# A change to a kernel

A Trainium2 kernel in raw Bass. Each change is traced through the code before it is run; then its result is given, and at the end why.

## The inputs

From the reference program:

~~~python
D_MODEL = 1024
BATCH = 1
SEQ = 512
DEPTH = 1
GLA_HEADS = 4
GLA_QK = D_MODEL // 2
GLA_V = D_MODEL
GLA_DK = GLA_QK // GLA_HEADS
GLA_DV = GLA_V // GLA_HEADS
GLA_LOWRANK = 16
GLA_LOGIT_NORM = 16.0
HGRN_EXPAND = 128
HGRN_HEADS = D_MODEL // HGRN_EXPAND
HGRN_K = D_MODEL
HGRN_V = D_MODEL
HGRN_DV = HGRN_V // HGRN_HEADS
D_FF = ((8 * D_MODEL // 3 + 255) // 256) * 256
CONV_W = 3
CHUNK = 64
EPS = 1e-6
IN_SIZES = (GLA_QK, GLA_QK, GLA_V, GLA_V, GLA_LOWRANK,
            HGRN_K, HGRN_K, HGRN_V, HGRN_V, D_MODEL, D_MODEL)
D_IN = sum(IN_SIZES)
kernel_name = "hybrid_gla_hgrn2_convffn_adaln"
_drawn_inputs = setup_inputs
def setup_inputs(seed: int = 0) -> dict:
    key = jax.random.key(seed)
    ks = jax.random.split(key, 20)
    def nrm(k, shape, scale):
        return jax.random.normal(k, shape, jnp.float32) * scale
    return {
        "x": nrm(ks[0], (BATCH, SEQ, D_MODEL), 1.0),
        "c": nrm(ks[1], (BATCH, D_MODEL), 1.0),
        "w_ada": nrm(ks[2], (DEPTH, D_MODEL, 6 * D_MODEL), 0.5 * D_MODEL ** -0.5),
        "b_ada": nrm(ks[3], (DEPTH, 6 * D_MODEL), 0.02),
        "norm_mix_w": 1.0 + nrm(ks[4], (DEPTH, D_MODEL), 0.02),
        "w_in": nrm(ks[5], (DEPTH, D_MODEL, D_IN), D_MODEL ** -0.5),
        "w_gk2": nrm(ks[6], (DEPTH, GLA_LOWRANK, GLA_QK), GLA_LOWRANK ** -0.5),
        "b_gk2": nrm(ks[7], (DEPTH, GLA_QK), 0.1),
        "gla_norm_w": 1.0 + nrm(ks[8], (DEPTH, GLA_DV), 0.02),
        "hgrn_lb": nrm(ks[9], (DEPTH + 1, HGRN_K), 0.1),
        "hgrn_norm_w": 1.0 + nrm(ks[10], (DEPTH, HGRN_DV), 0.02),
        "w_out": nrm(ks[11], (DEPTH, D_MODEL, D_MODEL), D_MODEL ** -0.5),
        "norm_ffn_w": 1.0 + nrm(ks[12], (DEPTH, D_MODEL), 0.02),
        "w_up": nrm(ks[13], (DEPTH, D_MODEL, 2 * D_FF), D_MODEL ** -0.5),
        "conv_w": nrm(ks[14], (DEPTH, CONV_W, 2 * D_FF), CONV_W ** -0.5),
        "conv_b": nrm(ks[15], (DEPTH, 2 * D_FF), 0.02),
        "w_down": nrm(ks[16], (DEPTH, D_FF, D_MODEL), D_FF ** -0.5),
        "final_norm_w": 1.0 + nrm(ks[17], (D_MODEL,), 0.02),
    }
def setup_inputs(seed=0):
    import zlib
    import numpy as np
    out = dict(_drawn_inputs(seed))
    spreads = {}
    factors = {'b_ada': 2.736,
     'norm_mix_w': 8.0,
     'w_gk2': 2.728,
     'b_gk2': 8.0,
     'gla_norm_w': 27.145,
     'hgrn_lb': 8.0,
     'hgrn_norm_w': 22.985,
     'norm_ffn_w': 22.748,
     'conv_b': 21.99,
     'final_norm_w': 8.503}
    for name, (base, spread) in spreads.items():
        noise = np.random.default_rng([zlib.crc32(name.encode()), seed]).standard_normal(out[name].shape)
        drawn = base * np.exp(spread * noise) if base else spread * noise
        out[name] = __import__('jax').numpy.asarray(drawn.astype(out[name].dtype))
    for name, factor in factors.items():
        out[name] = (out[name] * factor).astype(out[name].dtype)
    return out
~~~

## The kernel

This version passes the check below. Parts that the changes do not touch are left out, as marked.

~~~python
from contextlib import ExitStack
import concourse.bass as bass
from concourse import mybir
F32 = mybir.dt.float32
F32R = mybir.dt.float32r
BF16 = mybir.dt.bfloat16
U32 = mybir.dt.uint32
ALU = mybir.AluOpType
ACT = mybir.ActivationFunctionType
P = 128
D = 1024
T = 512
KT = D // P
TT = T // P
CHUNK = 64
NCH = T // CHUNK
GROUPS = 4
D_FF = 2816
FT = D_FF // P
GLA_QK, GLA_V, LOWRANK = 512, 1024, 16
GLA_DV = GLA_V // GROUPS
HGRN_DV = 128
LOGIT_NORM = 16.0
SCALE2 = 1.0 / 128
EPS = 1e-6
GQ, GK, GV, GG = 0, GLA_QK, 2 * GLA_QK, 2 * GLA_QK + GLA_V
GLR = GG + GLA_V
HQ = GLR + LOWRANK
HF, HI, HG, MA, MB = (HQ + i * D for i in range(1, 6))
UNITS = [(GV, 256), (GV + P, 256), (HI, 256), (HI + P, 256), (GQ, P), (GK, P),
# ... lines 31 to 33 left out
NU = len(UNITS)
U_MIX = 1
U_OUT = U_MIX + GROUPS * NU
U_UP = U_OUT + KT
U_DOWN = U_UP + 2 * FT
U_END = U_DOWN + FT
RING, RAW = 6, 3
AHEAD = 4
BY_DVE = (8, 9, 10, 12, 14, 16)
B_PROJ, B_MISC, B_STATE, B_O = 0, 2, 4, 6
V_BANKS = (1, 0, 4, 5)
OUT_BANKS = (0, 1, 4, 5)
MISC_Z = 2
MISC_T = (2, 3, 2)
MISC_S = (3, 2, 3)
MISC_SS = (3, 2, 3)
V_BADA, V_NMIX, V_NFFN, V_CONVB, V_LB, V_BGK = 0, 48, 56, 64, 108, 124
V_TAP0, V_TAP1, V_C, V_GNW, V_HNW, V_TAP2 = 128, 172, 216, 224, 226, 256
def slot(u):
    return (u + 5) % RING
def raw_slot(u):
    return (u + 2) % RAW
def raw_count(u):
    return u // RAW + 1
def taken_counts(n):
    if n in BY_DVE:
        return True, BY_DVE.index(n) + 1
    return False, len([m for m in range(n + 1) if m not in BY_DVE])
N_DVE = len(BY_DVE)
N_ACT = NU - N_DVE
def build(nc, x, c, w_ada, b_ada, norm_mix_w, w_in, w_gk2, b_gk2, gla_norm_w, hgrn_lb, hgrn_norm_w,
          w_out, norm_ffn_w, w_up, conv_w, conv_b, w_down, final_norm_w, out):
    ctx = ExitStack()
    with ctx:
        def sem(name):
            return ctx.enter_context(nc.semaphore(name))
        def sbuf(stack):
            def alloc(name, shape, dt=F32):
                return stack.enter_context(nc.sbuf_tensor(name, shape, dt))
            return alloc
# ... lines 74 to 145 left out
        xT_dram = nc.dram_tensor("xT_saved_dram", [P, KT, T], F32, kind="Internal").ap()
        ps = ctx.enter_context(nc.psum_tensor("ps", [P, 8, T], F32))
# ... lines 148 to 244 left out
        def unit_view(w):
            return w[0].rearrange("(k p) c -> p k c", p=P)
        win_v, wout_v, wup_v, wada_v = map(unit_view, (w_in, w_out, w_up, w_ada))
        wdown_v = w_down[0].rearrange("(f p) n -> f p n", p=P)
        def prod_wait(eng, g, n):
            m = n - 2
            gg = g
            if m < 0:
                m, gg = m + NU, g - 1
            dve, k = taken_counts(m)
            if dve:
                eng.wait_ge(taken_dve, gg * N_DVE + k)
            else:
                eng.wait_ge(taken_act, gg * N_ACT + k + 1)
        block = ctx.enter_context(nc.Block())
        @block.sync
        def _(sp):
            sp.wait_ge(rows_zero, 1)
            def row(dst, src, n):
                sp.dma_start(rows[dst % P:dst % P + n, dst // P, :], src).then_inc(rows_in, 16)
# ... lines 265 to 275 left out
            def ada0_load(q, k):
                if q:
                    sp.wait_ge(ada0_used, k + 1)
                sp.dma_start(ada_w0[:, k].rearrange("p (a d) -> p a d", a=2),
                             wada_v[:, k, 0:2 * D].rearrange("p (a d) -> p a d", a=2)[:, :, q * T:(q + 1) * T]
                             ).then_inc(ada0_in[k], 16)
            def first_load(u):
                if u >= RAW:
                    sp.wait_ge(lo_made, u - RAW + 1)
                c0 = UNITS[u - U_MIX][0] if u else GLR
                sp.dma_start(raw[:, raw_slot(u)], win_v[:, :, c0:c0 + P]).then_inc(raw_in[raw_slot(u)], 16)
            first_load(0)
# ... lines 288 to 296 left out
            def load(u, src, free):
                sp.wait_ge(lo_made, free)
                sp.dma_start(raw[:, raw_slot(u)], src).then_inc(raw_in[raw_slot(u)], 16)
            def group_loads(g, first):
                for n in range(NU):
                    c0, step = UNITS[n]
                    u = U_MIX + n
                    if not (first and u < 5):
                        load(u, win_v[:, :, bass.ds(g * step + c0, P)], g * NU + u - RAW + 1)
                    if 5 <= n < 13:
                        m = n - 5
                        if not (first and m < 2):
                            sp.wait_ge(ada_used, g * 8 + m - 1)
                        elif m == 0:
# ... lines 311 to 346 left out
        def _(pool):
# ... lines 348 to 363 left out
            for k in range(KT):
                pool.wait_ge(xT_made_dve if k % 2 else xT_made_act, k // 2 + 1)
                pool.tensor_tensor(xn[:, k], xT[:, k], rb[:], ALU.mult).then_inc(xn_made, 1)
            pool.wait_ge(xT_out, 16)
            pool.wait_ge(proj_done, 1)
            pool.memset(sT[:], 0.0).then_inc(mask_made, 1)
            def times_q(g, h, q):
                s = h % 2
                pool.wait_ge(exp_made, g * 15 + 5 * h + 4)
                pool.tensor_tensor(qs[:, s], qs[:, s], q, ALU.mult).then_inc(qq_made, 1)
                pool.wait_ge(exp_made, g * 15 + 5 * h + 5)
                pool.tensor_tensor(qe[:, s], qe[:, s], q, ALU.mult).then_inc(qq_made, 1)
            def gate_mul(g, w):
                pool.wait_ge(taken_dve, g * N_DVE + taken_counts(10 + 2 * w)[1])
                pool.wait_ge(taken_act, g * N_ACT + taken_counts(11 + 2 * w)[1] + 1)
                pool.tensor_tensor(gate[:, w], gate[:, w], gmul[:], ALU.mult).then_inc(gated, 1)
            def gated_y(g, w):
                pool.wait_ge(gated, g * 4 + w + 1)
                pool.wait_ge(normed, g * 4 + w + 1)
                pool.tensor_tensor(gate[:, w], gate[:, w], oe[:, w % 2], ALU.mult).then_inc(y_made, 1)
            def merge(g, w):
                pool.wait_ge(y_made, g * 4 + w + 1)
                pool.tensor_tensor(merged[:, bass.ds(g * 2 + (w - 2), 1), :].rearrange("p a t -> p (a t)"),
                                   gate[:, w - 2], gate[:, w], ALU.add).then_inc(merged_made, 1)
# ... lines 388 to 416 left out
        def _(act):
            def split_hi(u, count, free):
                act.wait_ge(raw_in[raw_slot(u)], count)
                if free is not None:
                    act.wait_ge(proj_done, free)
                act.activation(w_hi[:, slot(u)].rearrange("p k c -> p (k c)"),
                               raw[:, raw_slot(u)].rearrange("p k c -> p (k c)"), ACT.Copy).then_inc(hi_made, 1)
            def split_hi_g(g, n):
                u = U_MIX + n
                free = u - 5
                if 6 <= n < 10:
                    free = U_MIX + 4
                split_hi(u, (g * (NU // RAW) + raw_count(u)) * 16, g * NU + free)
# ... lines 430 to 463 left out
            def exps(g, h, inv):
                s = h % 2
                act.wait_ge(d_made, g * 6 + 2 * h + 2)
                if h == 2:
                    act.wait_ge(o_done, g * 4 + 2)
                act.activation(kp[:, s], d_last[:, s], ACT.Exp, scale=-inv).then_inc(exp_made, 1)
                act.activation(decay[:, h], bcum[:, s, CHUNK - 1::CHUNK], ACT.Exp, scale=inv).then_inc(exp_made, 1)
                act.activation(ks[:, s], d_ref[:, s], ACT.Exp, scale=-inv).then_inc(exp_made, 1)
                act.activation(qs[:, s], d_ref[:, s], ACT.Exp, scale=inv).then_inc(exp_made, 1)
                act.activation(qe[:, s], bcum[:, s], ACT.Exp, scale=inv).then_inc(exp_made, 1)
            def take_kT(g, h, u_free):
                act.wait_ge(turned, g * 3 + h + 1)
                act.wait_ge(u_done, g * 4 + u_free)
                act.activation(kT[:].rearrange("p t c -> p (t c)"), ps[:, MISC_T[h]], ACT.Copy).then_inc(kT_made, 1)
            def take_o(g, w, nw):
                act.wait_ge(o_done, g * 4 + w + 1)
                act.wait_ge(y_made, g * 4 + max(w - 1, 0))
                act.wait_ge(ss_done, g * 3 + w // 2)
                act.activation(sq[:, w % 2], ps[:, B_O + w % 2], ACT.Square).then_inc(sq_made, 1)
                act.activation(oe[:, w % 2], ps[:, B_O + w % 2], ACT.Copy, scale=nw).then_inc(o_taken, 1)
            def root(g, i, bank, dv):
                act.wait_ge(ss_done, g * 3 + i + 1)
                act.wait_ge(normed, g * 4 + (0, 2, 3)[i])
                act.activation(rn[:], ps[:, bank], ACT.Ln, bias=eps_c, scale=SCALE2 / dv).then_inc(ss_taken, 1)
                act.wait_ge(ss_taken, g * 3 + i + 1)
                act.activation(rn[:], rn[:], ACT.Exp, scale=-0.5).then_inc(rn_made, 1)
            act.wait_ge(xT_out, 16)
            def group(g, first):
                for n in range(NU):
                    if n == 0 and not first or n == 1 or n >= 5:
                        split_hi_g(g, n + AHEAD)
                    if n == 4:
# ... lines 496 to 501 left out
                    act.wait_ge(proj_done, g * NU + n + 2)
                    bank = ps[:, V_BANKS[n] if first and n < 4 else B_PROJ + (U_MIX + n) % 2]
                    if n < 4:
                        act.activation(v[:, n], bank, ACT.Copy).then_inc(taken_act, 1)
# ... lines 506 to 510 left out
                    if n in (6, 7):
                        i = n - 6
                        if i == 0:
                            act.wait_ge(la_made, g + 1)
                            act.wait_ge(scan_made, g * 3 + 1)
                        else:
                            act.wait_ge(kk_made, g * 6 + 2)
                        act.activation(lg[:, i], bank, ACT.Sigmoid).then_inc(sig_made, 1)
# ... lines 519 to 566 left out
            def split_u(u):
                split_hi(u, 16 * raw_count(u), u - 5)
# ... lines 569 to 575 left out
            for j in range(KT):
# ... lines 577 to 579 left out
                if j >= 3:
                    act.wait_ge(sq2_summed, j - 2)
                act.activation(n_tmp[:, j % 2] if j else rn2[:], hres[:, j], ACT.Square).then_inc(sq2_made, 1)
                act.wait_ge(a_ffn_made, 1)
                act.activation(prod[:, KT + j], hres[:, j], ACT.Copy, scale=a_ffn[:, j:j + 1]).then_inc(ha_made, 1)
# ... lines 585 to 594 left out
            def conv_unit(r, m):
                u = U_UP + m
                if not (isinstance(r, int) and m < 2):
                    split_hi(u + AHEAD, (r * 2 + raw_count(u + AHEAD)) * 16, r * 6 + u + AHEAD - 5)
                ch = r * 3 + (m // 2) + (m % 2) * FT
                act.wait_ge(proj_done, r * 6 + u + 1)
                act.activation(conv[:, m], ps[:, m], ACT.Identity, bias=vecs[:, bass.ds(ch + V_CONVB, 1)],
                               scale=vecs[:, bass.ds(ch + V_TAP2, 1)]).then_inc(conv_a, 1)
            def silu_unit(r, m):
                act.wait_ge(conv_made, r * 6 + m + 1)
                act.activation(conv[:, m], conv[:, m], ACT.Silu).then_inc(gate_made, 1)
# ... lines 606 to 617 left out
                u = U_UP + 42 + m
                split_hi(u + AHEAD, 16 * raw_count(u + AHEAD), u + AHEAD - 5)
                act.wait_ge(proj_done, u + 1)
                ch = 21 + m * FT
                act.activation(conv[:, m], ps[:, m], ACT.Identity, bias=vecs[:, V_CONVB + ch:V_CONVB + ch + 1],
                               scale=vecs[:, V_TAP2 + ch:V_TAP2 + ch + 1]).then_inc(conv_a, 1)
            act.wait_ge(conv_made, 43)
            act.activation(conv[:, 0], conv[:, 0], ACT.Silu).then_inc(gate_made, 1)
            def prod_hi(r, f, free):
                act.wait_ge(prod_made, r * 6 + f + 1)
                act.wait_ge(proj_done, free)
                act.activation(h_hi[:, f % 6], prod[:, bass.ds(r * 6 + f, 1), :].rearrange("p a t -> p (a t)"),
                               ACT.Copy).then_inc(p_hi_made, 1)
            for f in range(AHEAD):
                prod_hi(0, f, U_DOWN)
            with act.Fori(0, 3) as r:
                for m in range(6):
                    u = U_DOWN + m + AHEAD
                    split_hi(u, (r * 2 + raw_count(u)) * 16, r * 6 + u - 5)
                    prod_hi(r, m + AHEAD, r * 6 + max(u - 5, U_DOWN))
            act.activation(cols[:, 62:63], one_c, ACT.Sqrt).then_inc(start_act, 1)
            for t in range(TT):
                for half in range(2):
                    act.wait_ge(fin_step, 4 * t + 2 * half + 2)
                    act.activation(prod[:, half], hres_tok[:, t, half * T:(half + 1) * T], ACT.Square,
                                   accum_out=fss[:, 2 * t + half:2 * t + half + 1]).then_inc(fsq_made, 1)
                act.wait_ge(frs_made, 2 * t + 2)
                act.activation(frs[:, t:t + 1], frs[:, t:t + 1], ACT.Sqrt, scale=float(D)).then_inc(fsq_made, 1)
        @block.vector
        def _(dve):
            def split_lo(u, count):
                dve.wait_ge(hi_made, count)
                dve.tensor_tensor(w_lo[:, slot(u)].rearrange("p k c -> p (k c)"),
                                  raw[:, raw_slot(u)].rearrange("p k c -> p (k c)"),
                                  w_hi[:, slot(u)].rearrange("p k c -> p (k c)").bitcast(F32),
                                  ALU.subtract).then_inc(lo_made, 1)
            dve.memset(rows[:], 0.0).then_inc(rows_zero, 1)
            dve.memset(cols[:, 0:1], EPS).then_inc(cols_made, 1)
            dve.memset(cols[:, 1:2], 1.0).then_inc(cols_made, 1)
            dve.memset(qscale, float(SCALE2) ** 0.5).then_inc(cols_made, 1)
            for i in range(3):
                dve.wait_ge(vecs_turned, 3)
                dve.tensor_copy(vecs[:, i * P:(i + 1) * P], ps[:, 0, i * P:(i + 1) * P]).then_inc(vecs_made, 1)
            dve.wait_ge(vecs_made, 3)
            l0, l1 = vecs[:, V_LB:V_LB + 8], vecs[:, V_LB + 8:V_LB + 16]
            dve.tensor_tensor(lbt[:, 0], l0, l1, ALU.max).then_inc(start_dve, 1)
            dve.wait_ge(start_dve, 1)
            dve.tensor_tensor(lbt[:, 1], l0, lbt[:, 0], ALU.subtract).then_inc(start_dve, 1)
            dve.tensor_tensor(lbt[:, 2], l1, lbt[:, 0], ALU.subtract).then_inc(start_dve, 1)
            dve.wait_ge(cols_made, 3)
            dve.tensor_scalar(gnw, vecs[:, V_GNW:V_GNW + 2], qscale, None, ALU.mult).then_inc(start_dve, 1)
            dve.tensor_scalar(hnw, vecs[:, V_HNW:V_HNW + 1], qscale, None, ALU.mult).then_inc(start_dve, 1)
            dve.wait_ge(start_act, 2)
            dve.tensor_tensor(c_act, c_act, vecs[:, V_C:V_C + 8], ALU.mult).then_inc(start_dve, 1)
            dve.wait_ge(start_dve, 6)
            def ada0_rows(q, k):
                dve.wait_ge(ada0_in[k], 16 * (q + 1))
                if k == 0:
                    ins = dve.tensor_scalar(ada_acc0[:, q], ada_w0[:, 0], c_act[:, 0:1], None, ALU.mult)
                else:
                    dve.wait_ge(ada0_used, q * KT + k)
                    ins = dve.scalar_tensor_tensor(out=ada_acc0[:, q], in0=ada_w0[:, k], scalar=c_act[:, k:k + 1],
                                                   in1=ada_acc0[:, q], op0=ALU.mult, op1=ALU.add)
                ins.then_inc(ada0_used, 1)
            def ada0_finish(q):
                def half(ap):
                    return ap.rearrange("p (a b) -> p a b", b=8)[:, :, 4 * q:4 * q + 4]
                dve.wait_ge(ada0_summed, q + 1)
                dve.tensor_tensor(half(ada[:, 0:16]), ps[:, 7, 8 * q:8 * q + 8].rearrange("p (a b) -> p a b", b=4),
                                  half(vecs[:, V_BADA:V_BADA + 16]), ALU.add).then_inc(ada0_made, 1)
                dve.wait_ge(ada0_made, 2 * q + 1)
                dve.scalar_tensor_tensor(out=a_mix[:, 4 * q:4 * q + 4], in0=ada[:, 8 + 4 * q:12 + 4 * q], scalar=1.0,
                                         in1=vecs[:, V_NMIX + 4 * q:V_NMIX + 4 * q + 4],
                                         op0=ALU.add, op1=ALU.mult).then_inc(ada0_made, 1)
                dve.wait_ge(ada0_made, 2 * q + 2)
            def h_rest(k):
                dve.wait_ge(h_tmp_made, k + 1)
                dve.tensor_tensor(h_lo[:, k], h_tmp[:, k % 2], h_hi[:, k].bitcast(F32), ALU.subtract
                                  ).then_inc(h_lo_made, 1)
            for k in range(KT):
                ada0_rows(0, k)
                if k < 4:
                    j = 2 * k + 1
                    dve.wait_ge(x_turned, j + 1)
                    dve.tensor_copy(xT[:, j], ps[:, 2 + j % 4]).then_inc(xT_made_dve, 1)
                if k == 3:
                    dve.wait_ge(start_act, 6)
                    dve.tensor_scalar(rst, ssq, 1.0 / D, EPS, ALU.mult, ALU.add).then_inc(start_dve, 1)
                    dve.wait_ge(start_dve, 7)
                    dve.reciprocal(rst, rst).then_inc(start_dve, 1)
                if k in (3, 4, 5):
                    split_lo(k - 3, k - 2)
                if k == 5:
                    dve.wait_ge(start_act, 7)
                    for t in range(TT):
                        dve.tensor_scalar(h_tmp[:, 1, t * P:(t + 1) * P], ident[:], rst[:, t:t + 1], None,
                                          ALU.mult).then_inc(rdiag_made, 1)
            split_lo(3, 4)
            split_lo(4, 5)
            ada0_finish(0)
            rows_after = (1, 2, 2, 3)
            done = 0
            for k in range(4):
                h_rest(k)
                for _ in range(rows_after[k]):
                    ada0_rows(1, done)
                    done += 1
            ada0_finish(1)
            for k in range(4, KT):
                h_rest(k)
            split_lo(U_MIX + AHEAD, U_MIX + AHEAD + 1)
            dve.wait_ge(start_act, 8)
            dve.tensor_tensor(lbt[:, 3], lbt[:, 1], lbt[:, 2], ALU.add).then_inc(start_dve, 1)
            dve.wait_ge(start_dve, 9)
            dve.reciprocal(lbt[:, 4], lbt[:, 3]).then_inc(start_dve, 1)
            dve.wait_ge(start_dve, 10)
            dve.tensor_tensor(lb, lbt[:, 1], lbt[:, 4], ALU.mult).then_inc(start_dve, 1)
            dve.wait_ge(start_dve, 11)
            dve.tensor_scalar(omlb, lb, -1.0, 1.0, ALU.mult, ALU.add).then_inc(start_dve, 1)
            dve.wait_ge(gk2_in, 16)
            def decays(g, h, b):
                b3 = bcum[:, b].rearrange("p (c t) -> p c t", t=CHUNK)
                if h:
                    dve.wait_ge(ln_made, g * 2 + h)
                dve.wait_ge(exp_made, g * 15 + (0, 0, 5)[h])
                src = lg[:, max(h - 1, 0)]
                dve.tensor_tensor_scan(bcum[:, b], scan_mask[:], src, 0.0, ALU.mult, ALU.add).then_inc(scan_made, 1)
                dve.wait_ge(scan_made, g * 3 + h + 1)
                for dst, at in ((d_last, CHUNK - 1), (d_ref, CHUNK // 2 - 1)):
                    dve.tensor_tensor(dst[:, b].rearrange("p (c t) -> p c t", t=CHUNK), b3,
                                      b3[:, :, at:at + 1].to_broadcast([P, NCH, CHUNK]),
                                      ALU.subtract).then_inc(d_made, 1)
            def times_k(g, h):
                s = h % 2
                for i, e in enumerate((kp, ks)):
                    dve.wait_ge(exp_made, g * 15 + 5 * h + (1, 3)[i])
                    if h == 0:
                        ins = dve.tensor_tensor(e[:, s], e[:, s], key[:, 1], ALU.mult)
                    else:
                        ins = dve.scalar_tensor_tensor(out=e[:, s], in0=key[:, h - 1],
                                                       scalar=omlb[:, bass.ds(g * 2 + (h - 1), 1)], in1=e[:, s],
                                                       op0=ALU.mult, op1=ALU.mult)
                    ins.then_inc(kk_made, 1)
            def mask_scores(g, h):
                dve.wait_ge(scored, g * 3 + h + 1)
                dve.wait_ge(o_done, g * 4 + (0, 2, 3)[h])
                dve.memset(cols[:, 63:64], 0.0)
                dve.copy_predicated(sT[:], causal[:].bitcast(U32).unsqueeze(1).to_broadcast([P, TT, P]),
                                    ps[:, MISC_S[h]].rearrange("p (t i) -> p t i", i=P)).then_inc(sT_made, 1)
            def states(g, w, h):
                dve.wait_ge(o_done, g * 4 + w)
                for i in range(NCH - 1):
                    if i == 0:
                        dve.wait_ge(u_done, g * 4 + w + 1)
                    u = ps[:, B_STATE + i % 2, (i // 2) * P:(i // 2 + 1) * P]
                    if i == 0:
                        ins = dve.tensor_copy(state[:, 0], u)
                    else:
                        dve.wait_ge(state_made, g * 28 + 7 * w + i)
                        ins = dve.scalar_tensor_tensor(out=state[:, i], in0=state[:, i - 1],
                                                       scalar=decay[:, h, i:i + 1], in1=u,
                                                       op0=ALU.mult, op1=ALU.add)
                    ins.then_inc(state_made, 1)
            def silu(g, n, buf):
                dve.wait_ge(sig_made, g * 8 + (3, 4, 5, 6, 7, 8)[BY_DVE.index(n)])
                dve.tensor_tensor(buf, ps[:, B_PROJ + (U_MIX + n) % 2], buf, ALU.mult).then_inc(taken_dve, 1)
            def ada_rows(g, m):
                dve.wait_ge(ada_in[m % 2], (g * 4 + m // 2 + 1) * 16)
                if m == 0:
                    dve.wait_ge(ada_summed, g)
                    ins = dve.tensor_scalar(ada_acc[:], ada_w[:, 0], c_act[:, 0:1], None, ALU.mult)
                else:
                    dve.wait_ge(ada_used, g * KT + m)
                    ins = dve.scalar_tensor_tensor(out=ada_acc[:], in0=ada_w[:, m % 2], scalar=c_act[:, m:m + 1],
                                                   in1=ada_acc[:], op0=ALU.mult, op1=ALU.add)
                ins.then_inc(ada_used, 1)
            def norm(g, w, i):
                dve.wait_ge(rn_made, g * 3 + i + 1)
                dve.wait_ge(o_taken, g * 4 + w + 1)
                dve.tensor_tensor(oe[:, w % 2], oe[:, w % 2], rn[:], ALU.mult).then_inc(normed, 1)
            def gla_decays(g):
                dve.wait_ge(z_done, g + 1)
                dve.tensor_scalar(lg[:, 0], ps[:, MISC_Z], vecs[:, bass.ds(g + V_BGK, 1)], None, ALU.add
                                  ).then_inc(z_made, 1)
                dve.wait_ge(soft_step, g * 3 + 3)
                dve.scalar_tensor_tensor(out=lg[:, 0], in0=lg[:, 0], scalar=0.0, in1=lg[:, 1],
                                         op0=ALU.min, op1=ALU.subtract).then_inc(la_made, 1)
                dve.wait_ge(la_made, g + 1)
                decays(g, 0, 0)
            def group(g, first):
                if not first:
                    dve.wait_ge(z_done, g)
                dve.tensor_copy(gk2[0:LOWRANK, 0:P], gk2[32:32 + LOWRANK, bass.ds(g * P, P)]).then_inc(gk2_made, 1)
                if first:
                    dve.wait_ge(xT_out, 16)
                    dve.wait_ge(mask_made, 6)
                for n in range(NU):
                    ms = [n + AHEAD] if (n == 0 and not first or n == 1 or n >= 5) else ([6, 7, 8] if n == 4 else [])
                    for m in ms:
                        split_lo(U_MIX + m, g * NU + U_MIX + m + 1)
                    if n == (0 if first else 3):
                        gla_decays(g)
                    if 1 <= n < 9:
                        ada_rows(g, n - 1)
                    if n == 5:
                        dve.wait_ge(taken_act, g * N_ACT + taken_counts(5)[1] + 1)
                        times_k(g, 0)
                    if n == 6:
                        mask_scores(g, 0)
                    if n == 8:
                        silu(g, 8, qry[:, 0])
                        states(g, 0, 0)
                    if n == 9:
                        silu(g, 9, qry[:, 1])
                        decays(g, 1, 1)
                        states(g, 1, 0)
                        decays(g, 2, 0)
                    if n == 10:
                        times_k(g, 1)
                        silu(g, 10, gate[:, 0])
                    if n == 11:
                        times_k(g, 2)
                        mask_scores(g, 1)
                    if n == 12:
                        silu(g, 12, gate[:, 1])
                        states(g, 2, 1)
                    if n == 13:
                        norm(g, 0, 0)
                        norm(g, 1, 0)
                    if n == 14:
                        mask_scores(g, 2)
                        silu(g, 14, gate[:, 2])
                        states(g, 3, 2)
                    if n == 16:
                        silu(g, 16, gate[:, 3])
                        norm(g, 2, 1)
                    if n == 17:
                        dve.wait_ge(ada_summed, g + 1)
                        dve.tensor_tensor(ada[:, bass.ds(g * 8 + 16, 8)], ps[:, B_STATE + 1, 3 * P:3 * P + 8],
                                          vecs[:, bass.ds(g * 8 + V_BADA + 16, 8)], ALU.add).then_inc(ada_made, 1)
                        norm(g, 3, 2)
            group(0, True)
            with dve.Fori(1, GROUPS) as g:
                group(g, False)
            for k in range(KT):
                if k == 6:
                    split_lo(U_OUT + 4, U_OUT + 5)
                    split_lo(U_OUT + 5, U_OUT + 6)
                dve.wait_ge(m_hi_made, k + 1)
                dve.tensor_tensor(h_lo[:, k], merged[:, k], h_hi[:, k].bitcast(F32), ALU.subtract).then_inc(m_lo_made, 1)
            dve.wait_ge(ada_made, GROUPS)
            dve.scalar_tensor_tensor(out=a_ffn, in0=ada[:, 32:40], scalar=1.0, in1=vecs[:, V_NFFN:V_NFFN + 8],
                                     op0=ALU.add, op1=ALU.mult).then_inc(a_ffn_made, 1)
            dve.wait_ge(const_made, 3)
            dve.wait_ge(m_lo_made, KT)
            for j in range(KT):
                dve.tensor_scalar(prod[:, j // 4, (j % 4) * P:(j % 4 + 1) * P], ident[:], ada[:, 40 + j:41 + j], None,
                                  ALU.mult).then_inc(diag_made, 1)
            dve.wait_ge(xT_back, 16)
            for j in range(KT):
                if j >= 2:
                    split_lo(U_OUT + j + AHEAD, U_OUT + j + AHEAD + 1)
                dve.wait_ge(proj_done, U_OUT + max(j, 3) + 1)
                dve.scalar_tensor_tensor(out=hres[:, j], in0=ps[:, OUT_BANKS[j % 4]],
                                         scalar=ada[:, 16 + j:17 + j], in1=hres[:, j],
                                         op0=ALU.mult, op1=ALU.add).then_inc(hres_made, 1)
                if j:
                    dve.wait_ge(sq2_made, j + 1)
                    if j >= 2:
                        dve.wait_ge(sq2_summed, j - 1)
                    dve.tensor_tensor(rn2[:], rn2[:], n_tmp[:, j % 2], ALU.add).then_inc(sq2_summed, 1)
            dve.wait_ge(gf_done, 1)
            dve.tensor_copy(gf_b[:].rearrange("p (a b) -> p a b", a=2), ps[:, B_O:B_O + 2]).then_inc(gf_made, 1)
            def take_token_major(t):
                dve.wait_ge(ht_done, t + 1)
                dve.tensor_copy(hres_tok[:, t].rearrange("p (a b) -> p a b", a=2),
                                ps[:, B_O - 2 * (t % 2):B_O - 2 * (t % 2) + 2]).then_inc(ht_made, 1)
            for t in range(TT - 1):
                take_token_major(t)
            dve.wait_ge(rn2_step, 2)
            dve.wait_ge(ha_made, KT)
            for k in range(KT):
                if k >= 2:
                    dve.wait_ge(n_hi_made, k - 1)
                dve.tensor_tensor(n_tmp[:, k % 2], prod[:, KT + k], rn2[:], ALU.mult).then_inc(n_made, 1)
                dve.wait_ge(n_made, k + 1)
                dve.wait_ge(n_hi_made, k + 1)
                dve.scalar_tensor_tensor(out=h_lo[:, k], in0=n_tmp[:, k % 2], scalar=ada[:, 24 + k:25 + k],
                                         in1=h_hi[:, k].bitcast(F32), op0=ALU.add, op1=ALU.subtract
                                         ).then_inc(n_lo_made, 1)
                if k == 0:
                    take_token_major(TT - 1)
            split_lo(U_UP + 4, U_UP + 5)
            split_lo(U_UP + 5, U_UP + 6)
            def taps(r, m, b, end):
                ch = r * 3 + (m // 2) + (m % 2) * FT if end is None else end + (m % 2) * FT
                dve.wait_ge(conv_a, r * 6 + b + 1)
                dve.scalar_tensor_tensor(out=conv[:, m, 1:T], in0=ps[:, m, 0:T - 1],
                                         scalar=vecs[:, bass.ds(ch + V_TAP1, 1)], in1=conv[:, m, 1:T],
                                         op0=ALU.mult, op1=ALU.add).then_inc(conv_b_, 1)
                dve.wait_ge(conv_b_, r * 6 + b + 1)
                dve.scalar_tensor_tensor(out=conv[:, m, 2:T], in0=ps[:, m, 0:T - 2],
                                         scalar=vecs[:, bass.ds(ch + V_TAP0, 1)], in1=conv[:, m, 2:T],
                                         op0=ALU.mult, op1=ALU.add).then_inc(conv_made, 1)
            def up_round(r, first):
                for m in range(6):
                    u = U_UP + m + AHEAD
                    if not (first and m < 2):
                        split_lo(u, r * 6 + u + 1)
                    taps(r, m, m, None)
            up_round(0, True)
            with dve.Fori(1, 7) as r:
                up_round(r, False)
            for m in range(2):
                u = U_UP + 42 + m + AHEAD
                split_lo(u, u + 1)
                taps(0, m, 42 + m, 21)
            def prod_lo(r, f):
                dve.wait_ge(p_hi_made, r * 6 + f + 1)
                dve.tensor_tensor(h_lo[:, f % 6], prod[:, bass.ds(r * 6 + f, 1), :].rearrange("p a t -> p (a t)"),
                                  h_hi[:, f % 6].bitcast(F32), ALU.subtract).then_inc(p_lo_made, 1)
            for f in range(AHEAD):
                prod_lo(0, f)
            with dve.Fori(0, 3) as r:
                for m in range(6):
                    u = U_DOWN + m + AHEAD
                    split_lo(u, r * 6 + u + 1)
                    prod_lo(r, m + AHEAD)
            dve.wait_ge(gf_made, 1)
            dve.wait_ge(fw_in, 16)
            dve.wait_ge(ht_made, TT)
            for t in range(TT):
                for half in range(2):
                    d = slice(half * T, (half + 1) * T)
                    y = prod[:, 2 + half]
                    i = 4 * t + 2 * half
                    dve.wait_ge(y_done, 2 * t + half + 1)
                    dve.tensor_tensor(y, ps[:, 2 * t + half], gf_b[:, d], ALU.mult).then_inc(fin_step, 1)
                    dve.wait_ge(fin_step, i + 1)
                    dve.tensor_tensor(hres_tok[:, t, d], hres_tok[:, t, d], y, ALU.add).then_inc(fin_step, 1)
                dve.wait_ge(fsq_made, 3 * t + 2)
                dve.tensor_scalar(frs[:, t:t + 1], fss[:, 2 * t:2 * t + 1], fss[:, 2 * t + 1:2 * t + 2], EPS * D,
                                  ALU.add, ALU.add).then_inc(frs_made, 1)
                dve.wait_ge(frs_made, 2 * t + 1)
                dve.reciprocal(frs[:, t:t + 1], frs[:, t:t + 1]).then_inc(frs_made, 1)
                dve.wait_ge(fsq_made, 3 * t + 3)
                for half in range(2):
                    d = slice(half * T, (half + 1) * T)
                    dve.scalar_tensor_tensor(out=hres_tok[:, t, d], in0=hres_tok[:, t, d], scalar=frs[:, t:t + 1],
                                             in1=fw_b[:, d], op0=ALU.mult, op1=ALU.mult).then_inc(fin_made, 1)
        @block.tensor
        def _(pe):
            def three(dst, pairs, start=True, stop=True):
                n = len(pairs)
                for i, ((a_hi, a_lo), (b_hi, b_lo)) in enumerate(pairs):
                    pe.matmul(dst, a_hi, b_hi, start=start and i == 0, stop=False)
                    pe.matmul(dst, a_hi, b_lo, start=False, stop=False)
                    last = pe.matmul(dst, a_lo, b_hi, start=False, stop=stop and i == n - 1)
                return last
            def unit(u, bank):
                s = slot(u)
                return three(ps[:, bank], [((w_hi[:, s, k], w_lo[:, s, k]), (h_hi[:, k], h_lo[:, k]))
                                           for k in range(KT)])
            pe.wait_ge(rows_in, 16 * 11)
            pe.wait_ge(const_made, 3)
            for i in range(3):
                pe.transpose(ps[:, 0, i * P:(i + 1) * P], rows[:, i], ident[:]).then_inc(vecs_turned, 1)
            pe.wait_ge(x_in, 16)
            for k in range(KT):
                if k >= 4:
                    pe.wait_ge(xT_made_dve if k % 2 else xT_made_act, (k - 4) // 2 + 1)
                for t in range(TT):
                    last = pe.transpose(ps[:, 2 + k % 4, t * P:(t + 1) * P], x_tok[:, t, k * P:(k + 1) * P], ident[:])
                last.then_inc(x_turned, 1)
            pe.wait_ge(rdiag_made, TT)
            for t in range(TT):
                last = pe.matmul(ps[:, 6, t * P:(t + 1) * P], ones[:], h_tmp[:, 1, t * P:(t + 1) * P],
                                 start=True, stop=True)
            last.then_inc(rb_done, 1)
            def ada0_sums(q):
                pe.wait_ge(ada0_used, KT * (q + 1))
                for m in range(8):
                    last = pe.matmul(ps[:, 7, 8 * q + m:8 * q + m + 1], ada_acc0[:, q, m * P:(m + 1) * P],
                                     ones[:, 0:1], start=True, stop=True)
                last.then_inc(ada0_summed, 1)
            ada0_sums(0)
            pe.wait_ge(vecs_made, 3)
            pe.wait_ge(lo_made, U_MIX + AHEAD)
            pe.wait_ge(xT_made_act, KT // 2)
            pe.wait_ge(xT_made_dve, KT // 2)
            for k in range(KT):
                pe.wait_ge(h_lo_made, k + 1)
                last = three(ps[:, B_MISC], [((w_hi[:, slot(0), k], w_lo[:, slot(0), k]), (h_hi[:, k], h_lo[:, k]))],
                             start=k == 0, stop=k == KT - 1)
                if k == KT - 1:
                    last.then_inc(proj_done, 1)
                for t in range(TT):
                    if k == 3 and t == 1:
                        ada0_sums(1)
                    tok = slice(t * P, (t + 1) * P)
                    last = three(ps[:, V_BANKS[t]].rearrange("p (a b) -> p a b", b=P),
                                 [((h_hi[:, k, tok], h_lo[:, k, tok]), (w_hi[:, 0:4, k], w_lo[:, 0:4, k]))],
                                 start=k == 0, stop=k == KT - 1)
                    if k == KT - 1:
                        last.then_inc(proj_done, 1)
            def turn(g, h):
                pe.wait_ge(kk_made, g * 6 + 2 * h + 1)
                for t in range(TT):
                    last = pe.transpose(ps[:, MISC_T[h], t * P:(t + 1) * P], kp[:, h % 2, t * P:(t + 1) * P], ident[:])
                last.then_inc(turned, 1)
            def score(g, h):
                pe.wait_ge(kk_made, g * 6 + 2 * h + 2)
                pe.wait_ge(qq_made, g * 6 + 2 * h + 1)
                half = CHUNK // 2
                for t in range(TT):
                    for j in range(0, P, half):
                        i = slice(t * P + j, t * P + (j // CHUNK + 1) * CHUNK)
                        last = pe.matmul(ps[j:j + half, MISC_S[h], i], ks[:, h % 2, t * P + j:t * P + j + half],
                                         qs[:, h % 2, i], start=True, stop=True)
                last.then_inc(scored, 1)
            def chunk_states(g, w, h):
                pe.wait_ge(kT_made, g * 3 + h + 1)
                pe.wait_ge(state_made, g * 28 + 7 * w)
                for i in range(NCH - 1):
                    if w == 0 and i == 1:
                        pe.wait_ge(ada_made, g)
                    rows_ = slice(CHUNK * (i % 2), CHUNK * (i % 2) + CHUNK)
                    last = pe.matmul(ps[:, B_STATE + i % 2, (i // 2) * P:(i // 2 + 1) * P], kT[rows_, i // 2],
                                     v[rows_, i // 2, w * P:(w + 1) * P], start=True, stop=True)
                last.then_inc(u_done, 1)
# ... lines 1048 to 1060 left out
            def square_sums(g, i, w):
                if i == 0:
                    pe.wait_ge(sq_summed, g + 1)
                else:
                    pe.wait_ge(sq_made, g * 4 + w + 1)
                pe.matmul(ps[:, MISC_SS[i]], ones[:], sq[:, w % 2], start=True, stop=True).then_inc(ss_done, 1)
            def low_rank(g):
                pe.wait_ge(gk2_made, g + 1)
                pe.wait_ge(taken_act, g * N_ACT + 1)
                if not isinstance(g, int):
                    pe.wait_ge(ss_taken, g * 3)
                pe.matmul(ps[:, MISC_Z], gk2[0:LOWRANK, 0:P], lrT[:], start=True, stop=True).then_inc(z_done, 1)
            def group(g, first):
                for n in range(NU):
                    u = U_MIX + n
                    if n == 0 and not first:
                        pe.wait_ge(lo_made, g * NU + U_MIX + 4)
                    elif n >= 4:
                        pe.wait_ge(lo_made, g * NU + u + 1)
                    if first and n == 4:
                        low_rank(0)
                    if first and n in (4, 5):
                        pe.wait_ge(taken_act, n - 2)
                    elif not (first and n < 4):
                        prod_wait(pe, g, n)
                    bank = B_PROJ + u % 2
                    if first and n < 4:
                        continue
                    if n < 4:
                        tok = slice(n * P, (n + 1) * P)
                        last = three(ps[:, bank].rearrange("p (a b) -> p a b", b=P), [((h_hi[:, k, tok], h_lo[:, k, tok]),
                                                    (w_hi[:, 0:4, k], w_lo[:, 0:4, k])) for k in range(KT)])
                    else:
                        last = unit(u, bank)
                    last.then_inc(proj_done, 1)
# ... lines 1096 to 1142 left out
            def interleaved(u0, banks, ready, step):
                pe.wait_ge(lo_made, u0 + 4)
                for k in range(KT):
                    pe.wait_ge(ready, step * (k + 1))
                    for i, bank in enumerate(banks):
                        s = slot(u0 + i)
                        last = three(ps[:, bank], [((w_hi[:, s, k], w_lo[:, s, k]), (h_hi[:, k], h_lo[:, k]))],
                                     start=k == 0, stop=k == KT - 1)
                        if k == KT - 1:
                            last.then_inc(proj_done, 1)
# ... lines 1153 to 1166 left out
            def token_major(t):
                if t == 0:
                    pe.wait_ge(gf_made, 1)
                if t == 1:
                    pe.wait_ge(hres_made, KT)
                if t >= 2:
                    pe.wait_ge(ht_made, t - 1)
                for k in range(KT):
                    last = pe.transpose(ps[:, B_O - 2 * (t % 2) + k // 4, (k % 4) * P:(k % 4 + 1) * P],
                                        hres[:, k, t * P:(t + 1) * P], ident[:])
                last.then_inc(ht_done, 1)
# ... lines 1178 to 1182 left out
            def up_unit(r, m, b):
                pe.wait_ge(lo_made, r * 6 + U_UP + b + 1)
                return unit(U_UP + m, m)
# ... lines 1186 to 1197 left out
            def down(f_slot, u, t, half, start=False, stop=False):
                s = slot(u)
                tok = slice(t * P, (t + 1) * P)
                cols_ = slice(4 * half, 4 * half + 4)
                return three(ps[:, 2 * t + half].rearrange("p (a b) -> p a b", b=P),
                             [((h_hi[:, f_slot, tok], h_lo[:, f_slot, tok]),
                               (w_hi[:, s, cols_], w_lo[:, s, cols_]))], start=start, stop=stop)
            def down_unit(f, start):
                for t in range(TT):
                    for half in range(2):
                        last = down(f % 6, U_DOWN + f, t, half, start=start)
                last.then_inc(proj_done, 1)
# ... lines 1210 to 1226 left out
_INS = ["x", "c", "w_ada", "b_ada", "norm_mix_w", "w_in", "w_gk2", "b_gk2", "gla_norm_w", "hgrn_lb",
        "hgrn_norm_w", "w_out", "norm_ffn_w", "w_up", "conv_w", "conv_b", "w_down", "final_norm_w"]
def kernel(**inputs):
# ... lines 1230 to 1234 left out
    for name in _INS:
        a = np.ascontiguousarray(inputs[name])
        arrays[f"in_{name}_dram"] = a
        args.append(nc.dram_tensor(f"in_{name}_dram", a.shape, mybir.dt.from_np(a.dtype), kind="ExternalInput").ap())
    out = nc.dram_tensor("out_dram", (1, T, D), F32, kind="ExternalOutput").ap()
# ... lines 1240 to 1243 left out
~~~

## The check

Each version is built for the chip and then run in the instruction-level simulator with its race detector on. The run must end, and the outputs must be finite and agree with the reference within bounds. A version can fail by a data race, a semaphore race, a deadlock, NaN or inf, wrong values, a read of memory that it has not written, or a refusal by the build. The simulator fills memory that was never written with NaN and refuses most reads of bytes that still belong to an earlier tile. The race detector takes semaphore waits and drains, with what follows from them, as order. Queue order serves between TensorE's matmuls and transposes, except in the row-tile case below; on another engine it does not order a compute instruction's write after an earlier compute instruction's read, whatever the distance. It also counts as data races, when nothing orders them, two engines on one PSUM bank and 32-partition quadrant, reads included; two matmuls from different row tiles of one tiling mode into one bank and quadrant; and two Pool instructions in which different Q7 cores both read or both write the same 16 partitions, the cores being counted from each operand's start partition. A wait on an engine's compute instruction covers its earlier compute instructions. Most reads of SBUF or PSUM bytes last written under another tensor's name are refused, padding included.

## Change 1, to the kernel above

~~~diff
--- before.py
+++ after.py
@@ -815,10 +815,14 @@
                     ms = [n + AHEAD] if (n == 0 and not first or n == 1 or n >= 5) else ([6, 7, 8] if n == 4 else [])
                     for m in ms:
                         split_lo(U_MIX + m, g * NU + U_MIX + m + 1)
-                    if n == (0 if first else 3):
+                    if first and n == 1:
                         gla_decays(g)
-                    if 1 <= n < 9:
+                    if first and 5 <= n < 13:
+                        ada_rows(g, n - 5)
+                    if not first and 1 <= n < 9:
                         ada_rows(g, n - 1)
+                    if not first and n == 3:
+                        gla_decays(g)
                     if n == 5:
                         dve.wait_ge(taken_act, g * N_ACT + taken_counts(5)[1] + 1)
                         times_k(g, 0)
~~~

### Trace

1. Hunks, all in the DVE `group`.
 - `gla_decays(g)`, first group: moved from n=0 to n=1, now after `split_lo` of unit 6. Touches `lg`, `bcum`, `d_last`, `d_ref`, `z_made`, `la_made`, `scan_made`, `d_made`.
 - `ada_rows`, first group: moved from n=1..8 to n=5..12. Touches `ada_w`, `ada_acc`, `ada_in`, `ada_used`.
 - Later groups: `ada_rows` stays at n=1..8. `gla_decays` stays at n=3, but now follows `ada_rows(g, 2)`.

2. `gla_decays(0)` at n=1. The DVE enters the group with six splits done (units 0 to 4, then `split_lo(U_MIX + AHEAD, ...)` for unit 5), so `lo_made` = 6. At n=1 it runs `split_lo(6, 7)`, which waits `hi_made` >= 7. Unit 6 is loaded by SP at its n=5, where `load` waits `lo_made` >= 0+6-3+1 = 4, already met. PE issues `low_rank(0)` at n=4 after `lo_made` >= 6, also met, and `z_done` does not depend on unit 6.
 Does ACT wait for `z_made` before its split of unit 6? ACT splits it at its n=1, and its softplus lines are left out. If they stand at n=0, the DVE would wait for `hi_made` 7 while ACT waits for `z_made`. This stays open and carries no verdict.

3. `ada_rows` in later groups. At n=3, `ada_rows(g, 2)` waits `ada_in[0]` >= (g*4+2)*16. SP issues that load at its n=7 after `sp.wait_ge(ada_used, g * 8 + m - 1)` with m=2, that is g*8+1. `ada_rows(g, 0)` at n=1 supplies it. SP's unit 8 load at n=7 needs `lo_made` >= g*18+6, which the DVE's n=0 split of unit 5 supplies. Nothing in that chain needs `gla_decays(g)` first on the printed lines. `ada_rows` and `gla_decays` share no buffer, so data order is kept.

4. `ada_rows` in the first group, consumer counts. `ada_rows(0, m)` now runs at n=m+5 and leaves `ada_used` = m+1. So `ada_used` is 1 only after DVE n=5 and 2 only after n=6. `ada_used` is distinct from `ada0_used`; its increment is `ins.then_inc(ada_used, 1)` inside `ada_rows`.

5. SP in the first group. Each trip runs `load(u, ...)`, then for 5 <= n < 13 the adaLN part with m=n-5.
 - n=5: unit 6, then m=0, no `ada_used` wait.
 - n=6: unit 7 (`lo_made` >= 5), then m=1, no wait.
 - n=7: unit 8 (`lo_made` >= 6), then m=2: `if not (first and m < 2): sp.wait_ge(ada_used, g * 8 + m - 1)`, that is `ada_used` >= 1.
 - n=8: unit 9 (`lo_made` >= 7) is issued only past that wait.

 The rest of this block is left out, but the printed wait precedes the n=8 load in SP program order.

6. What does the DVE need before reaching n=5? At n=4 `ms` is [6, 7, 8], so it runs `split_lo(7, 8)`, `split_lo(8, 9)`, `split_lo(9, 10)`. The last begins with `dve.wait_ge(hi_made, 10)`. ACT increments `hi_made` once per unit in `split_hi`, so the tenth increment belongs to unit 9. For unit 9, `raw_slot(9)` = 11 % 3 = 2 and `raw_count(9)` = 4, so ACT waits `raw_in[2]` >= 64. Units 0, 3, 6 and 9 use slot 2, so the fourth 16 is unit 9's own load. Unit 12 cannot stand in for it, being later on SP's queue.

7. Closing the chain: DVE n=4 waits for `hi_made` 10; ACT waits for unit 9's load; SP stands at n=7 on `ada_used` >= 1; that increment comes from `ada_rows(0, 0)`, now at DVE n=5 behind the blocked `split_lo`. The cycle is DVE to ACT to SP to DVE. In the old order, `ada_rows(0, 0)` ran at n=1 and m=3 was already consumed by n=4, so the same SP waits were met.

8. Is there slack through the ring or a prefetch? Only units below 5 skip `load` in the first group; unit 9 goes through it. Only m=0 and 1 skip the `ada_used` wait. A middle trip shows the same shape: DVE n=s splits unit s+5, loaded at SP n=s+4, behind the SP n=s+3 wait `ada_used` >= s-3, supplied at DVE n=s+1. The stall is structural and independent of timing. PE cannot relieve it, since it never increments `ada_used`.

9. Weighing. Step 2's open question would also be a deadlock, somewhat earlier, if it held. The certain fault on the printed lines is the cycle of steps 5 to 7, met in the first group before any output is stored. No race or wrong value was found ahead of it. The Trainium skill page "Debugging Trainium Hangs" names an unsatisfiable set of semaphore waits as a usual cause of kernel hangs, and this is one. The forecast is a deadlock, with DVE at n=4, ACT on unit 9 and SP on `ada_used`.

Verdict before the run: it deadlocks (chance of passing: 3 in 100).

### Result

The version deadlocked.

~~~text
DeadlockException: Deadlock detected!
simulate(): machine quiescent with 42 timeline(s) still parked — deadlock:
  core 0 I-111: parked on SemWait { wait: SyncWait { sync_type: semaphore, id: 147, ant_name: Some("ada_used"), wait_mode: sem_ge_imm, wait_value: Some(1), wait_reg: None }, receive_overhead_ns: 0 }
  core 0 I-1926: parked on SemWait { wait: SyncWait { sync_type: semaphore, id: 142, ant_name: Some("hi_made"), wait_mode: sem_ge_imm, wait_value: Some(10), wait_reg: None }, receive_overhead_ns: 7 }
  core 0 I-3240: parked on SemWait { wait: SyncWait { sync_type: semaphore, id: 145, ant_name: Some("taken_act"), wait_mode: sem_ge_imm, wait_value: Some(6), wait_reg: None }, receive_overhead_ns: 29 }
[cut]
~~~

## Trying a fix

Steps 5 to 7 found it: `ada_used` parked at 1 is SP's m=2 wait at n=7, and `hi_made` parked at 10 is the DVE's `split_lo(9, 10)` at n=4. `ada_rows(0, 0)` must precede that split; the rest of the message is cut.

~~~diff
--- before.py
+++ after.py
@@ -818,6 +818,6 @@
                     if first and n == 1:
                         gla_decays(g)
-                    if first and 5 <= n < 13:
-                        ada_rows(g, n - 5)
+                    if first and 3 <= n < 11:
+                        ada_rows(g, n - 3)
                     if not first and 1 <= n < 9:
                         ada_rows(g, n - 1)
~~~

`ada_rows(0, 0)` at n=3 frees SP's n=7 wait before unit 9 is split. From DVE n=5, splitting unit n+5 needs `ada_used` n-3, exactly what n-1 has supplied, through m=5 at n=8. The rows stay later than originally, and `gla_decays(0)` stays at n=1, which the run already passed. The last row comes at n=10; a left-out PE sum waiting earlier could deadlock, but its result is read at n=17, so this is unlikely. Chance of passing: 87 in 100.

The patched version passed the check.

The patched version passed the check, though it was not run on a chip. The run bears out that the rows come early enough for the DVE's splits, and that the guess about PE's left-out sum did no harm here. The patch cures the fault: each row now precedes the split whose load needs it. It gives up two of the four trips by which the change delayed `ada_rows` in the first group; the move of `gla_decays` stays.

## Why change 1 failed

The deciding rule comes from the code: each queue stops at its unmet wait, so what stands behind that wait on SP is not issued. Before the change `ada_rows(0, 0)` to `ada_rows(0, 2)` ran at DVE n=1 to 3, ahead of the three splits of n=4. A chip would hang too, since the debugging page names unsatisfiable semaphore waits as a cause; not run there.

The trace in hindsight. Steps 5 to 7 decided it. Step 7 is false in "m=3 was already consumed by n=4" as a state before the splits that block: in the old order `split_lo` precedes `ada_rows` within n=4, so only m=0 to 2 were done and `ada_used` was 3, still above the 1 needed.

Step 2's doubt about softplus lines rested on left-out code. The first result settles it: the DVE got past `gla_decays(0)` at n=1, and the patched version keeps it there. Step 8's "it never increments `ada_used`" rested partly on left-out PE lines. Its general count, split s against a supply at s+1, recounts correctly.

To carry over. When a consumer that frees a shared load queue is moved later in its engine's loop, find the queue's wait on it and check that the consumer still precedes every wait on its own engine that needs, directly or through another engine, a load queued behind that wait, especially where one trip takes several units at once.
